# A change to a kernel

A Trainium2 kernel in Tile for eight cores. Each change is traced through the code before it is run; then its result is given, and at the end why.

## The inputs

From the reference program:

~~~python
D_MODEL = 1024
BATCH = 1
SEQ = 1024
DEPTH = 1
DEC_BATCH = 1
DEC_SEQ = 256
PAST_LEN = 128
D_MIX = D_MODEL
HEAD_DIM = 64
D_ATTN = D_MIX // 2
N_HEADS = D_ATTN // HEAD_DIM
N_KV_HEADS = 2
Q_PER_KV = N_HEADS // N_KV_HEADS
D_KV = N_KV_HEADS * HEAD_DIM
D_CONV = D_MIX - D_ATTN
CONV_WIDTH = 31
CONV_PAD = CONV_WIDTH // 2
D_IN = D_ATTN + 2 * D_KV + 2 * D_CONV
N_EXPERTS = 16
CAPACITY_FACTOR = 2
D_EXPERT = D_MODEL
GRID_W = 64
ROPE_THETA = 10000.0
ROPE_AXIS_DIM = HEAD_DIM // 2
Q_BLOCK = 128
EPS = 1e-6
kernel_name = "hybrid_conformer_axialgqa_ec_moe_encoder"
_drawn_inputs = setup_float32
def setup_float32(seed: int = 0) -> dict:
    key = jax.random.key(0)
    ks = jax.random.split(key, 24)
    f32 = jnp.float32
    nrm = lambda k, shape, sc: jax.random.normal(k, shape, f32) * sc
    D = D_MODEL
    return {
        "x_prompt": nrm(ks[0], (BATCH, SEQ, D), 1.0),
        "x_sample": nrm(ks[1], (DEC_BATCH, DEC_SEQ, D), 1.0),
        "c_prompt": nrm(ks[2], (BATCH, D), 1.0),
        "c_sample": nrm(ks[3], (DEC_BATCH, D), 1.0),
        "ada_w": nrm(ks[4], (DEPTH, D, 6 * D), 0.5 * D ** -0.5),
        "ada_b": nrm(ks[5], (DEPTH, 6 * D), 0.02),
        "norm_mix": 1.0 + nrm(ks[6], (DEPTH, D), 0.05),
        "w_in": nrm(ks[7], (DEPTH, D, D_IN), D ** -0.5),
        "q_norm": 1.0 + nrm(ks[8], (DEPTH, HEAD_DIM), 0.05),
        "k_norm": 1.0 + nrm(ks[9], (DEPTH, HEAD_DIM), 0.05),
        "conv_w": nrm(ks[10], (DEPTH, CONV_WIDTH, 1, D_CONV), CONV_WIDTH ** -0.5),
        "conv_b": nrm(ks[11], (DEPTH, D_CONV), 0.02),
        "conv_ln_g": 1.0 + nrm(ks[12], (DEPTH, D_CONV), 0.05),
        "conv_ln_b": nrm(ks[13], (DEPTH, D_CONV), 0.02),
        "w_out": nrm(ks[14], (DEPTH, D_MIX, D), D_MIX ** -0.5),
        "norm_ffn": 1.0 + nrm(ks[15], (DEPTH, D), 0.05),
        "w_router": nrm(ks[16], (DEPTH, D, N_EXPERTS), D ** -0.5),
        "w_gate": nrm(ks[17], (DEPTH, N_EXPERTS, D, D_EXPERT), D ** -0.5),
        "w_up": nrm(ks[18], (DEPTH, N_EXPERTS, D, D_EXPERT), D ** -0.5),
        "w_down": nrm(ks[19], (DEPTH, N_EXPERTS, D_EXPERT, D), D_EXPERT ** -0.5),
    }
def setup_float32(seed=0):
    import zlib
    import numpy as np
    out = dict(_drawn_inputs(seed))
    spreads = {}
    factors = {'ada_b': 3.94,
     'norm_mix': 6.786,
     'q_norm': 8.0,
     'k_norm': 8.0,
     'conv_b': 8.0,
     'conv_ln_g': 7.046,
     'conv_ln_b': 8.0,
     'norm_ffn': 5.212}
    for name, (base, spread) in spreads.items():
        noise = np.random.default_rng([zlib.crc32(name.encode()), seed]).standard_normal(out[name].shape)
        drawn = base * np.exp(spread * noise) if base else spread * noise
        out[name] = __import__('jax').numpy.asarray(drawn.astype(out[name].dtype))
    for name, factor in factors.items():
        out[name] = (out[name] * factor).astype(out[name].dtype)
    return out
def setup_inputs():
    return {k: jnp.asarray(v).astype(jnp.bfloat16) for k, v in setup_float32(0).items()}
~~~

## The kernel

This version passes the check below. Parts that the changes do not touch are left out, as marked.

~~~python
import numpy as np
from concourse import mybir
import concourse.bass as bass
from concourse.libnrt import PhysicalAddress, get_dma_mask_from_physical, logical_to_physical_core_id
from concourse.kernels.custom_comms.operand import DstId, remote_transfer
C8 = ("core_a", "core_b", "hbm")
BF, F32, F16, F32R, I32 = (mybir.dt.bfloat16, mybir.dt.float32, mybir.dt.float16,
                           mybir.dt.float32r, mybir.dt.int32)
A = mybir.AluOpType
AF = mybir.ActivationFunctionType
X = mybir.AxisListType.X
G8 = [list(range(8))]
# ... lines 13 to 38 left out
def _root_route(arm):
    rank = arm.logical % 8
    cores = [logical_to_physical_core_id(arm.logical - rank + r, arm.pa.node_id % 4, trn_type="TRN2") for r in range(8)]
    assert cores[rank] == arm.pa.phys
    masks = [[e for e in range(16) if get_dma_mask_from_physical(c, cores[0]) >> e & 1] for c in cores]
    root = PhysicalAddress.from_phys(cores[0])
    return rank, DstId(rid=root.rid, pnc=root.pnc), masks
def kernel(tc, ins, outs):
    nc = tc.nc
    V, S, T, P, SY = nc.vector, nc.scalar, nc.tensor, nc.gpsimd, nc.sync
# ... lines 49 to 67 left out
    def after(inst, on):
        tc.add_manual_dep(inst.ins, on.ins.name, SYNC, reason="stage the loads")
        return inst
    def exchange(*moves, turns=None):
        with tc.collective(replica_groups=G8, shared_outs=[m[0] for m in moves], sems=len(moves)) as cc:
            incs = [cc.remote_dma_broadcast_einops(o, i, remote_sem=s_, **{kind: pat})
                    for (o, i, kind, pat), s_ in zip(moves, cc.sems)]
            for m in turns or range(len(moves)):
                cc.wait_inc(cc.sems[m], incs[m], acquire=[moves[m][0]])
    A2A, AG = ("rearrange", "R p S f -> S p R f"), ("repeat", "R p f -> S p R f")
    with tc.sbuf_pool(name="wts", bufs=1) as wp, tc.sbuf_pool(name="per", bufs=1) as pp, \
            tc.tile_pool(name="dr", bufs=1, space=bass.MemoryType.DRAM) as dp, \
            tc.psum_pool(name="psa", bufs=1, reuse_waits="tile") as pa:
        wo = wp.tile([128, 8, 1024], BF, name="wo")
        wg = [wp.tile([128, 8, 1024], BF, name="wg0"), None]
        wu = [wp.tile([128, 8, 1024], BF, name="wu0"), None]
        wd = [None, None]
        xo = pp.tile([128, 1024], BF, name="xo")
# ... lines 86 to 88 left out
        identf = pp.tile([128, 128], F32, name="identf")
# ... lines 90 to 97 left out
        rows_p = [rows_pt[:, i] for i in range(4)]
        rows_s = [rows_st[:, i] for i in range(3)]
        mixT = pp.tile([128, 8, 160], F16, name="mixT")
        iota_s = pp.tile([128, 128], F16, name="iota_s")
        iota_a = pp.tile([128, 128], F16, name="iota_a")
        iota_t = pp.tile([128, 1024], F16, name="iota_t")
        eps = pp.tile([128, 1], F32, name="eps")
# ... lines 105 to 110 left out
        with tc.sbuf_pool(name="ph1", bufs=1) as q1:
            with tc.psum_pool(name="ps1", bufs=1, reuse_waits="tile") as psp:
# ... lines 113 to 142 left out
                SY.dma_start(out=ada1[:], in_=ins["ada_w"][0][:, 0:2048])
                SY.dma_start(out=xo[:], in_=ins["x_prompt"][0])
                SY.dma_start(out=xs[:], in_=ins["x_sample"][0])
                rows = q1.tile([74, 128], BF, name="rows")
                for a, n, nm in ((0, 8, "norm_mix"), (16, 48, "ada_b"), (8, 8, "norm_ffn"), (64, 4, "conv_ln_g"), (68, 4, "conv_ln_b")):
                    SY.dma_start(out=rows[a:a + n], in_=ins[nm][0].rearrange("(k p) -> k p", p=128))
                for i, nm in enumerate(("q_norm", "k_norm")):
                    SY.dma_start(out=rows[72 + i:73 + i].rearrange("p (h f) -> p h f", h=2),
# ... lines 151 to 153 left out
                SY.dma_start(out=wk[:], in_=wv[:, :, 512:768])
# ... lines 155 to 157 left out
                ada2 = wg[0][:, 0:4].rearrange("p a f -> p (a f)")
# ... lines 159 to 164 left out
                with tc.issue_after(idi.ins):
                    V.tensor_scalar(cl[:], rc[:], -40.0, None, op0=A.max)
                S.activation(cf[:], cl[:], AF.Exp, scale=-1.0)
                S.activation(cf[:], cf[:], AF.Ln, bias=1.0)
                sgi = S.activation(cf[:], cf[:], AF.Exp, scale=-1.0)
                V.tensor_tensor(sc[:], cf[:], rc[:], op=A.mult)
# ... lines 171 to 177 left out
                for c in range(0, 8, 4):
                    after(SY.dma_start(out=wq[:, c:c + 4], in_=wv[:, c:c + 4, 0:512]), modi)
                SY.dma_start(out=cst[:], in_=const_d[:, :])
                SY.dma_start(out=wrow[:], in_=ins["conv_w"][0].rearrange("w o c -> w (o c)"))
                SY.dma_start(out=rope[:], in_=rope_d[bass.ds(pid, 1), :, :, :].rearrange("o p a b -> p (o a) b"))
                for c in range(0, 8, 4):
                    SY.dma_start(out=wgt[:, c:c + 4], in_=wv[:, c:c + 4, 1280:1792])
                for c in range(0, 8, 4):
                    SY.dma_start(out=wvl[:, c:c + 4], in_=wv[:, c:c + 4, 768:1280])
                SY.dma_start(out=cbr[:], in_=bc(ins["conv_b"][0:1, :], [128, 64]))
                for c in range(2):
                    SY.dma_start(out=ada2[:, 2048 * c:2048 * c + 2048], in_=ins["ada_w"][0][:, 2048 + 2048 * c:4096 + 2048 * c])
                SY.dma_start(out=wr[:], in_=ins["w_router"][0].rearrange("(k p) e -> p k e", p=128))
                SY.dma_start(out=idxb[:], in_=idx_d[bass.ds(pid, 1), :, :].rearrange("o p c -> p (o c)"))
# ... lines 192 to 196 left out
                with tc.issue_after(sgi.ins):
                    S.activation(xn[:], xo[:], AF.Square, accum_out=ssq[:, 0:1])
                with tc.issue_after(modi.ins):
                    V.scalar_tensor_tensor(xns[:], xs[:], 1.0, xs[:], op0=A.mult, op1=A.mult, accum_out=ssq[0:32, 1:2])
                rsqrt(rst[:], rst[:], ssq[:], 1.0 / 1024)
                V.tensor_scalar(xn[:], xo[:], rst[:, 0:1], None, op0=A.mult)
                xni = V.tensor_scalar(xns[:], xs[:], rst[0:32, 1:2], None, op0=A.mult)
                pr_ = b1("prow", BF, 1024)
                T.transpose(pr_[:, 0:74], rows[:], identb[0:74, 0:74])
                with tc.issue_after(xni.ins):
# ... lines 207 to 211 left out
                for k in range(8):
                    T.transpose(pxv(k), xn[:, 128 * k:128 * k + 128], identf[:])
                for k in range(8):
                    pxi = T.transpose(pxs[:, 32 * k:32 * k + 32], xns[:, 128 * k:128 * k + 128], identf[0:32, 0:32])
                with tc.issue_after(pxi.ins):
# ... lines 217 to 219 left out
                P.tensor_copy(g2m[:], cst[:, 0:128])
                P.tensor_copy(hsr[:], cst[:, 128:256])
# ... lines 222 to 225 left out
                V.tensor_reduce(md1[:].rearrange("p a b -> p (a b)"), mall[:].rearrange("p r f -> p f r"), axis=X, op=A.add)
                V.tensor_tensor(md1[:], md1[:], bc(rcol[:, 16:32].unsqueeze(2), [128, 16, 2]), op=A.add)
                V.scalar_tensor_tensor(gs[:], md1[:, 8:16], 1.0, bc(rcol[:, 0:8].unsqueeze(2), [128, 8, 2]), op0=A.add, op1=A.mult)
# ... lines 229 to 231 left out
                for k in range(8):
                    if k < 4:
                        S.activation(hh[:, k, 0:128], pxv(k), AF.Identity, scale=gs[:, k, 0:1], bias=md1[:, k, 0:1])
                    else:
                        V.tensor_scalar(hh[:, k, 0:128], pxv(k), gs[:, k, 0:1], md1[:, k, 0:1], op0=A.mult, op1=A.add)
                pxs3 = pxs[:, 0:256].rearrange("p (k f) -> p k f", k=8)
                V.tensor_tensor(h32[:, :, 128:160], pxs3, bc(gs[:, :, 1:2], [128, 8, 32]), op=A.mult)
                V.tensor_tensor(h32[:, :, 128:160], h32[:, :, 128:160], bc(md1[:, 0:8, 1:2], [128, 8, 32]), op=A.add)
                V.tensor_copy(hh[:, :, 128:160], h32[:, :, 128:160])
                for k in range(8):
                    if k < 4:
                        V.tensor_scalar(h32[:, k, 0:128], pxv(k), gs[:, k, 0:1], md1[:, k, 0:1], op0=A.mult, op1=A.add)
                    else:
                        S.activation(h32[:, k, 0:128], pxv(k), AF.Identity, scale=gs[:, k, 0:1], bias=md1[:, k, 0:1])
                hli = V.tensor_tensor(hl[:, 0:4], h32[:, 0:4], hh[:, 0:4], op=A.subtract)
                V.tensor_tensor(hl[:, 4:8], h32[:, 4:8], hh[:, 4:8], op=A.subtract)
                def proj(dst, w, c0, part=2):
                    for k in range(8):
                        T.matmul(dst, lhsT=w[:, k, c0:c0 + 128], rhs=(hl if part == 1 else hh)[:, k],
# ... lines 251 to 255 left out
                RQ = q1.tile([128, 8, 2, 160], F32R, name="RQ")
                RQS = q1.tile([128, 2, 256], F32R, name="RQS")
                for t_ in (RQ[64:128].rearrange("p r a f -> p (r a f)"), RQS[64:128].rearrange("p a f -> p (a f)")):
                    P.memset(t_.bitcast(F32), 0.0)
                P.memset(RQ[64:65, :, 1].bitcast(F32), 1.0)
                P.memset(RQS[64:65, 1].bitcast(F32), 1.0)
                P.memset(wcol[:], 0.0)
                A2 = q1.tile([128, 1056 + 288], F16, name="A2")
                P.memset(A2[:], 0.0)
# ... lines 265 to 272 left out
                def project(i):
                    n, w, offs, gcol = parts[i]
                    for j, c0 in enumerate(offs):
                        for h in range(2):
                            proj(pz[i][:, 160 * j:160 * j + 160], w, c0, h)
                    V.tensor_scalar(fl(zq[i], n), pz[i][:, 0:160 * n], rcol[:, gcol:gcol + 1], None, op0=A.mult)
                    S.activation(fl(sq[i], n), pz[i][:, 0:160 * n], AF.Square)
                def rotate(i):
# ... lines 281 to 287 left out
                    V.tensor_tensor(t1[i][:, 0:n], zq[i][:, 0:n].bitcast(F32), bc(C_, [128, n, 160]), op=A.mult)
                    V.tensor_tensor(t2[i][:, 0:n], psw[:, 0:m].rearrange("p (b f) -> p b f", b=n), bc(S_, [128, n, 160]), op=A.mult)
                    V.tensor_tensor(t2[i][:, 0:n], t2[i][:, 0:n], t1[i][:, 0:n], op=A.add)
                    if i == 0:
                        V.tensor_tensor(t1[0][:, 0], t2[0][:, 0], rs[0][:, 0], op=A.mult)
                        for g in range(2):
                            P.tensor_copy(sqk[:, 4 * g:4 * g + 4, 1], bc(t1[0][64 * g:64 * g + 64, 0:1], [64, 4, 160]))
                    else:
                        for par in range(2):
                            hp = slice(64 * par, 64 * par + 64)
                            d0 = 4 * (i - 1) + par
                            qki_ = V.tensor_tensor(sqk[:, d0:d0 + 3:2, 0], t2[i][hp], rs[i][hp], op=A.mult)
# ... lines 300 to 302 left out
                with tc.issue_after(hli.ins):
                    V.tensor_copy(wcol[0:64], pw[0:64, 0:31:2])
                V.tensor_copy(wcol[64:128, 0:15], pw[0:64, 1:31:2])
                P.tensor_tensor(Wd[:], bc(cst[:, 384:448].unsqueeze(1), [128, 16, 64]), bc(wcol[:].unsqueeze(2), [128, 16, 64]), op=A.mult)
# ... lines 307 to 314 left out
                exchange((RQ[0:64].rearrange("p r a f -> p r (a f)"), sqk[:].rearrange("p r a f -> p r (a f)"), *A2A))
# ... lines 316 to 318 left out
                for i in range(2):
# ... lines 320 to 323 left out
                    S.activation(gci, gci, AF.Exp, scale=-1.0)
                    S.activation(gci, gci, AF.Ln, bias=1.0)
                    S.activation(gci, gci, AF.Exp, scale=-1.0)
                for i in range(2):
                    for j in range(2):
                        proj(pvl[i][:, 160 * j:160 * j + 160], wvl, 256 * i + 128 * j)
                    for par in range(2):
                        hp = slice(64 * par, 64 * par + 64)
                        V.tensor_tensor(sa[:, 4 * i + par:4 * i + par + 3:2], pvl[i][hp, 0:320].rearrange("p (b f) -> p b f", b=2),
                                        gc[hp, 2 * i:2 * i + 2], op=A.mult)
                vc = q1.tile([128, 1, 160], F16, name="vc")
                vai = S.copy(vc[:, 0], pv[:, 0:160])
                for g in range(2):
                    P.tensor_copy(sv[:, 4 * g:4 * g + 4], bc(vc[64 * g:64 * g + 64], [64, 4, 160]))
# ... lines 338 to 345 left out
                last = {}
                def seq(eng, fn, *a, **k):
                    if eng in last:
                        with tc.issue_after(last[eng].ins):
                            i_ = fn(*a, **k)
                    else:
                        i_ = fn(*a, **k)
                    last[eng] = i_
                    return i_
                Mt, Ot, Ct, fb = b1("Mt"), b1("Ot"), b1("Ct"), b1("fb")
# ... lines 356 to 366 left out
                P.memset(vaug[:, :, 64:65], 1.0)
                mv = q1.tile([128, 2, 2], F32, name="mv")
                P.memset(mv[:], 1.0)
                def score(t, c=0):
                    pS = b1("pS")
                    if t < 8:
                        seq("T", T.matmul, pS[:], lhsT=RQ[:, t, 0, 0:128], rhs=RQ[:, 4 * c:4 * c + 4, 1, 0:128], start=True, stop=True)
                        seq("V", V.tensor_reduce, mxh[:, t, c:c + 1], pS[:], axis=X, op=A.max)
                        if t % 2 and c:
                            seq("V", V.tensor_tensor, mx[:, t - 1:t + 1], mxh[:, t - 1:t + 1, 0], mxh[:, t - 1:t + 1, 1], op=A.max)
                    else:
                        seq("T", T.matmul, pS[:, 0:256], lhsT=RQS[:, 0, 128 * (t - 8):128 * (t - 8) + 128], rhs=RQS[:, 1], start=True, stop=True)
                        seq("V", V.tensor_reduce, mx[:, t:t + 1], pS[:, 0:256], axis=X, op=A.max)
                def maxrow(t0):
                    bk = Mt if t0 < 8 else Ct
# ... lines 382 to 388 stand in the diff
                def keys(t0, kt):
                    pr_t = t0 < 8
                    qs = RQ[:, t0:t0 + 2, 0, 0:128] if pr_t else RQS[:, 0]
                    pT_ = b1("pT")
                    for i in range(2):
                        kk = RQ[:, kt + i, 1, 0:128] if pr_t else RQS[:, 1, 128 * i:128 * i + 128]
                        seq("T", T.matmul, pT_[:, 256 * i:256 * i + 256], lhsT=kk, rhs=qs, start=True, stop=True)
                    pe = q1.tile([128, 2, 256], F16, name="pe", tag="pe", bufs=8)
                    pes[t0].append((kt, pe))
                    seq("S", S.activation, pe[:].rearrange("p a b -> p (a b)"), pT_[:], AF.Exp, scale=0.125)
# ... lines 399 to 406 stand in the diff
                                seq("T", T.matmul, pO[:, 65 * j:65 * j + 65], lhsT=pe[:, i, 128 * j:128 * j + 128],
                                    rhs=vaug[:, kt + i + (0 if pr_t else 8)], start=(kt + i == 0), stop=(kt + i == nk - 1))
                    rc_ = q1.tile([128, 2, 1], F32, name="rc_", tag="rc_", bufs=2)
                    ov = pO.rearrange("p (a f) -> p a f", a=2)
                    seq("V", V.reciprocal, rc_[:], ov[:, :, 64:65])
                    if pr_t:
                        return seq("V", V.tensor_tensor, mixa[:, t0:t0 + 2], ov[:, :, 0:64], bc(rc_[:], [128, 2, 64]), op=A.mult)
                    for s in range(4):
                        ps_ = slice(32 * s, 32 * s + 32)
                        r = seq("V", V.tensor_tensor, smixa[:, s::4], ov[ps_, :, 0:64], bc(rc_[ps_], [32, 2, 64]), op=A.mult)
                    return r
                def conv_steps():
                    for t in range(10):
                        dst = Ct[:, 64 * t:64 * t + 64] if t < 8 else fb[:, 64 * t - 512:64 * t - 448]
                        o = 128 * t if t < 8 else 1056 + 128 * (t - 8)
                        for i in range(16):
                            yield seq("T", T.matmul, dst, lhsT=A2[:, o + 2 * i:o + 2 * i + 128], rhs=Wd[:, i], start=(i == 0), stop=(i == 15))
                cgen = conv_steps()
                def conv(n):
                    for _ in range(n):
                        next(cgen)
                def vtrans():
# ... lines 429 to 431 left out
                    return seq("S", S.copy, vaug[:, :, 0:64], pvt[:, 0:640].rearrange("p (t f) -> p t f", t=10))
                for a in range(2):
                    P.tensor_copy(RQS[0:64, a].rearrange("p (r f) -> p r f", r=8), RQ[0:64, :, a, 128:160])
# ... lines 435 to 437 left out
                P.tensor_copy(vsm[:].rearrange("p (r f) -> p r f", r=8), RV[:, :, 128:160])
                pvt = Ot[:, 0:320].bitcast(F16)
                P.tensor_copy(A2[64:128, 14:1038], A2[0:64, 15:1039])
                P.tensor_copy(A2[64:128, 1070:1326], A2[0:64, 1071:1327])
                def stage(wt, src, c0, c1, on):
                    for i_ in wload(wt, src, c0, c1):
                        after(i_, on)
# ... lines 445 to 447 left out
                def modulation_rows():
                    seq("V", V.tensor_reduce, md[:].rearrange("p a b -> p (a b)"), mall2[:].rearrange("p r f -> p f r"), axis=X, op=A.add)
                    seq("V", V.tensor_tensor, md[:], md[:], bc(rcol[:, 32:64].unsqueeze(2), [128, 32, 2]), op=A.add)
                    seq("V", V.scalar_tensor_tensor, vec7[:, 1::4].rearrange("p s k -> p k s"), md[:, 16:24], 1.0,
                        bc(rcol[:, 8:16].unsqueeze(2), [128, 8, 2]), op0=A.add, op1=A.mult)
                    P.tensor_copy(vec7[:, 0::4].rearrange("p s k -> p k s"), md[:, 0:8])
                    P.tensor_copy(vec7[:, 2::4].rearrange("p s k -> p k s"), md[:, 8:16])
                    P.tensor_copy(vec7[:, 3], md[:, 24:32, 0])
                def modulation_bcast():
                    prw = Mt[0:56, 0:64].bitcast(F16)
                    seq("T", T.transpose, prw, vec7[:].rearrange("p a b -> p (a b)"), identh[:])
                    seq("S", S.copy, rowT[:], prw)
                    SY.dma_start(out=rd[:], in_=rowT[:])
                def rows_bcast(on):
                    for i in range(3):
                        after(SY.dma_start(out=rows_pt[:, i], in_=bc(rd[8 * i:8 * i + 8].rearrange("a b -> (a b)").unsqueeze(0), [128, 1024])), on)
                    for g in range(4):
                        SY.dma_start(out=rows_st[32 * g:32 * g + 32],
                                     in_=bc(rd[32:56].rearrange("(i g c) b -> g i (c b)", i=3, g=4)[g].unsqueeze(0), [32, 3, 256]))
                    SY.dma_start(out=rows_pt[:, 3], in_=bc(rd[24:32].rearrange("a b -> (a b)").unsqueeze(0), [128, 1024]))
# ... lines 468 to 477 left out
                def ln_scale():
                    seq("S", S.activation, rl[:], mv[:, :, 1], AF.Ln, bias=eps[:])
                    seq("S", S.activation, rl[:], rl[:], AF.Exp, scale=-0.5)
                def fill(n):
                    for _ in range(n):
                        seq("T", T.matmul, fb[:], lhsT=zz[:, 0:128], rhs=zz[:], start=True, stop=True)
                def ln_norm():
# ... lines 485 to 490 stand in the diff
                        for i in range(2):
                            c = 2 * h + i
                            seq("T", T.transpose, pyv[:, i, 0:128], yn[:, 128 * c:128 * c + 128], identh[:])
                            seq("T", T.transpose, pyv[:, i, 128:160], yns[:, 128 * c:128 * c + 128], identh[0:32, 0:32])
                        for i in range(2):
                            c = 2 * h + i
                            seq("V", V.tensor_scalar, yf[:, c], pyv[:, i], rcol[:, 64 + c:65 + c], rcol[:, 68 + c:69 + c], op0=A.mult, op1=A.add)
                        yh = ye_[:, 2 * h:2 * h + 2]
                        seq("V", V.tensor_scalar, yh, yf[:, 2 * h:2 * h + 2], -40.0, None, op0=A.max)
                        seq("S", S.activation, yh, yh, AF.Exp, scale=-1.0)
                        seq("S", S.activation, yh, yh, AF.Ln, bias=1.0)
                        seq("S", S.activation, yh, yh, AF.Exp, scale=-1.0)
# ... lines 503 to 516 stand in the diff
                conv(32), score(4, 1), keys(2, 0), score(5, 0)
                modulation_rows()
                conv(32), score(5, 1), keys(2, 2), values(0), score(6, 0)
                modulation_bcast()
                conv(32), score(6, 1), keys(2, 4), maxrow(4)
                conv(32), keys(2, 6), score(7, 0), score(8), score(9)
                seq("V", V.tensor_tensor, mixc[:], Ct[:].rearrange("p (a b) -> p a b", a=8), bc(cbr[:].unsqueeze(1), [128, 8, 64]), op=A.add)
                conv(32), keys(4, 0), score(7, 1), keys(4, 2)
                for s in range(4):
                    ps_ = slice(32 * s, 32 * s + 32)
                    smc = seq("V", V.tensor_tensor, smixc[:, s::4], fb[ps_, 0:128].rearrange("p (a f) -> p a f", a=2),
                              bc(cbr[ps_].unsqueeze(1), [32, 2, 64]), op=A.add)
                rows_bcast(smc)
                exchange((Rc[:], mixc[:], *A2A), (Rsc[:], smixc[:], *A2A))
                maxrow(8), keys(4, 4), maxrow(6), keys(4, 6)
                values(2)
                keys(8, 0), keys(6, 0), keys(6, 2)
                values(4)
                keys(6, 4), keys(6, 6)
                ln_stats(0)
                values(8)
# ... lines 538 to 545 stand in the diff
                for g in range(4):
                    P.tensor_copy(xos[32 * g:32 * g + 32], xs[:, 256 * g:256 * g + 256])
                po_ = [b1(f"po{c}") for c in range(2)]
                pos = b1("pos")
                def project_out(ss, c):
                    for s in ss:
                        seq("T", T.matmul, po_[c][:], lhsT=mixT[:, s, 0:128], rhs=wo[:, s, 512 * c:512 * c + 512], start=(s == 0), stop=(s == 7))
                def project_samples(ss):
                    for s in ss:
                        for g in range(4):
                            seq("T", T.matmul, pos[32 * g:32 * g + 32, 0:256], lhsT=mixT[:, s, 128:160], rhs=wo[:, s, 256 * g:256 * g + 256],
                                start=(s == 0), stop=(s == 7), tile_position=(0, 32 * g))
                pav = Ot[:, 0:320].bitcast(F16).rearrange("p (c f) -> p c f", c=4)
                for c in range(4):
                    seq("T", T.transpose, pav[:, c, 0:128], Ra[:].rearrange("p a b -> p (a b)")[:, 128 * c:128 * c + 128], identh[:])
# ... lines 561 to 574 stand in the diff
            def ps1(nm, dt=F32, n=512):
# ... lines 576 to 581 stand in the diff
            x1s = q2.tile([128, 256], F32, name="x1s")
            s2 = q2.tile([128, 4], F32, name="s2")
            s2p = q2.tile([128, 1], F32, name="s2p")
            jks = jk[:, 0:256]
            r2 = q2.tile([128, 2], F32, name="r2")
# ... lines 587 to 592 left out
            h2Ts = q2.tile([128, 8, 128], F16, name="h2Ts")
            P.memset(h2Ts[:], 0.0)
            seq("V", V.tensor_tensor, x1s[:], pos[:, 0:256], rows_s[0][:], op=A.mult)
            seq("V", V.tensor_tensor, x1s[:], x1s[:], xos[:], op=A.add)
# ... lines 597 to 616 stand in the diff
                seq("V", V.scalar_tensor_tensor, h2o[:, hc], ht[:, hc], r2[:, 0:1], rows_p[2][:, hc], op0=A.mult, op1=A.add)
            phs = ps1("phs", F16, 1024)
            for b in range(2):
                seq("T", T.transpose, phs[:, 128 * b:128 * b + 128], h2so[:, 128 * b:128 * b + 128], identh[:])
            seq("S", S.copy, h2Ts[:].rearrange("p (g b) t -> p b g t", b=2)[:, :, :, 0:32],
                phs[:, 0:256].rearrange("p (b g t) -> p b g t", b=2, g=4))
            for c in (0, 1):
                ph = ps1("ph", F16, 1024)
# ... lines 625 to 627 left out
                    seq("V", V.tensor_copy, h2T[:, 4:8].rearrange("p a b -> p (a b)"), ph[:, 0:512])
                else:
                    seq("S", S.copy, h2T[:, 0:4].rearrange("p a b -> p (a b)"), ph[:, 0:512])
            seq("S", S.copy, x1h[:].rearrange("p a b -> p (a b)"), x1)
            pl = ps1("pl")
            for k in range(8):
                seq("T", T.matmul, pl[:, 16:32], lhsT=h2Ts[:, k], rhs=wr[:, k], start=(k == 0), stop=(k == 7))
# ... lines 635 to 641 stand in the diff
            dum = q2.tile([128, 1], F32, name="dum")
            sm = q2.tile([128, 2], F32, name="sm")
            kx = q2.tile([128, 8, 4], F32, name="kx")
            lv = pl[:, 0:32].rearrange("p (i e) -> p i e", i=2)
            V.tensor_reduce(mm[:], lv, axis=X, op=A.max, negate=True)
            for i in range(2):
                ai = S.activation(af[:, i], lv[:, i], AF.Exp, bias=mm[:, i:i + 1], accum_out=sm[:, i:i + 1])
            with tc.issue_after(ai.ins):
                S.activation(dum[:], eps[:], AF.Silu)
            V.reciprocal(sm[:], sm[:])
            V.tensor_tensor(af[:], af[:], bc(sm[:].unsqueeze(2), [128, 2, 16]), op=A.mult)
# ... lines 653 to 657 left out
            ks = q2.tile([32, 8, 4], F32, name="ks")
# ... lines 659 to 663 left out
            exchange((h2a[:, :, 0:512], h2o[:, 0:512], *AG), (kr[:], kx[:], *A2A), (ks[:], kx[0:32], *A2A),
                     (h2a[:, :, 512:1024], h2o[:, 512:1024], *AG), (sd[:], h2so[:], "repeat", "R p f -> S R p f"), turns=(1, 2, 0, 3, 4))
            for g in range(4):
                with tc.issue_after(kxi.ins):
                    V.tensor_copy(x1n[:, 2 * g:2 * g + 2].rearrange("p a b -> p (a b)"), x1s[32 * g:32 * g + 32])
            kcs = q2.tile([128, 2, 2], F32, name="kcs")
            h2s = q2.tile([128, 2, 1024], F16, name="h2s")
# ... lines 671 to 677 stand in the diff
            rkv = [q2.tile([128, 8], F32, name=f"rkv{e}") for e in range(2)]
            ohs = q2.tile([128, 2, 2, 32], F16, name="ohs")
            gis = q2.tile([128, 2, 2, 2], F16, name="gis")
            rks = q2.tile([128, 2, 2], F32, name="rks")
            V.memset(rks[:], 0.0)
            xe = q2.tile([128, 2, 8, 160], F16, name="xe")
            sl_own = q2.tile([128, 2, 2], F32, name="sl_own")
            sls_own = q2.tile([32, 2, 2], F32, name="sls_own")
            krow = q2.tile([128, 2, 1024], F32, name="krow", tag="krow", bufs=1)
# ... lines 687 to 699 stand in the diff
            wd[1] = q2.tile([128, 8, 1024], BF, name="wd1")
            pks = ps1("pks")
            for e in range(2):
                for s in range(8):
                    T.transpose(pks[:, 256 * e + 32 * s:256 * e + 32 * s + 32], bc(ks[:, s, 2 + e:3 + e], [32, 128]), identf[0:32, 0:32])
            def compare(e, s):
                if s in ON_ACT[e]:
                    return S.activation(ja[:], krow[:, e], AF.Sign, scale=-1.0, bias=kr[:, s, e:e + 1], accum_out=rka[e][:, s:s + 1])
# ... lines 708 to 714 stand in the diff
                        prev = f_(*a_)
                    else:
                        with tc.issue_after(prev.ins):
                            prev = f_(*a_)
                return prev
            def gather(e):
                if e == 0:
                    b2_ = ps2("pxe0")
                    bk = [b2_[:, 0:512], b2_[:, 512:1024]] + [ps1("pxe")[:] for _ in range(2)]
                else:
                    b2_ = [ps2("pxe2") for _ in range(2)]
                    bk = [b2_[i // 2][:, 512 * (i % 2):512 * (i % 2) + 512] for i in range(4)]
                pv2 = [b_[:, 0:320].rearrange("p (a c) -> p a c", a=2) for b_ in bk]
                gm, lv_ = wm, lv
                for n, s in enumerate(order):
                    for k in range(8):
                      with tc.issue_after(gm.ins):
                        gm = T.matmul(pv2[k // 2][:, k % 2, 0:128], lhsT=h2a[:, s, 128 * k:128 * k + 128], rhs=oh[:, e, s],
# ... lines 733 to 738 left out
                for k2 in range(4):
                    cp = (S.copy if k2 % 2 else V.tensor_copy)
                    if e == 0 and k2 % 2:
                        with tc.issue_after(la.ins):
                            r.append(cp(xe[:, e, 2 * k2:2 * k2 + 2], pv2[k2]))
                    elif e == 0:
                        with tc.issue_after(lv_.ins):
                            r.append(cp(xe[:, e, 2 * k2:2 * k2 + 2], pv2[k2]))
                    else:
# ... lines 748 to 772 stand in the diff
                                          accum_out=rks[:, e, h:h + 1])
                    with tc.issue_after(lp.ins):
                        lp = P.tensor_scalar(ohs[:, e, h], iota_a[:, 0:32], 768.0, rks[:, e, h:h + 1], op0=A.subtract, op1=A.is_equal)
                return la, lp
            la, lp = sample_ranks(0, la, lp)
            with tc.issue_after(la.ins):
                la = S.copy(krow[:, 1], pk1[:])
            ca, cv = gather(0)
            la, lv = ca, cv
            def slots():
                for e in range(2):
                    V.tensor_copy(gi[:, e, :, 0], kr[:, :, e])
                    V.tensor_copy(gi[:, e, :, 1], tokc[:])
                    V.tensor_copy(gis[:, e, :, 0], kcs[:, :, e])
                    V.tensor_copy(gis[:, e, :, 1], tokc[:, 0:2])
                    pg = ps1("pg")
                    for s in range(8):
                        T.matmul(pg[:, 0:2], lhsT=oh[:, e, s], rhs=gi[:, e, s], start=(s == 0), stop=(s == 7))
# ... lines 791 to 794 left out
                stage(wd[1], ins["w_down"][0, 1], 0, 8, si)
# ... lines 796 to 800 left out
            def gate_up(e, hm=None, la=la, lp=lp):
                for f in range(8):
                    pgu = ps1("pgu")
                    for k in range(8):
                        T.matmul(pgu[:, 0:160], lhsT=wg[e][:, k, 128 * f:128 * f + 128], rhs=xe[:, e, k], start=(k == 0), stop=(k == 7))
                    for k in range(8):
                        m = T.matmul(pgu[:, 160:320], lhsT=wu[e][:, k, 128 * f:128 * f + 128], rhs=xe[:, e, k], start=(k == 0), stop=(k == 7))
                    sg = q2.tile([128, 160], F32, name="sg", tag="sg", bufs=2)
                    if e == 0 and f == 0:
                        hm = lv
                    with tc.issue_after(la.ins):
                        la = sgi2 = S.activation(sg[:], pgu[:, 0:160], AF.Silu)
                    with tc.issue_after(hm.ins):
                        hm = V.tensor_tensor(hid[e][:, f], pgu[:, 160:320], sg[:], op=A.mult)
                    if e == 0 and f < 4:
                        la = chain(la, [(compare, (1, 2 * f + 1))])
                        hm = chain(hm, [(compare, (1, 2 * f))])
                        lp = chain(lp, [(onehot, (1, 2 * f)), (onehot, (1, 2 * f + 1))])
                    if e == 0 and f == 4:
                        la, lp = sample_ranks(1, la, lp)
                    for _ in range(3 if e else 0):
                        hm = scatter(hm)
                return m, hm
            def down(e):
                pyd = ps2("pyd")
                for c in range(2):
# ... lines 827 to 829 left out
                    V.tensor_tensor(ys[e][:, 4 * c:4 * c + 4, 0:128], pyd[:, 512 * c:512 * c + 512].rearrange("p (r d) -> p r d", r=4),
                                    rows_p[3][:, 512 * c:512 * c + 512].rearrange("p (r d) -> p r d", r=4), op=A.mult)
                pys = ps1("pys")
# ... lines 833 to 836 left out
                V.tensor_tensor(ys[e][:, :, 128:160], pys[:, 0:256].rearrange("p (k c) -> p k c", k=8),
                                bc(g2s[:].unsqueeze(2), [128, 8, 32]), op=A.mult)
# ... lines 839 to 843 left out
            with tc.issue_after(gm.ins):
# ... lines 845 to 849 left out
            SY.dma_start(out=sls[:], in_=sls_d[:].rearrange("(h r) t x -> (r t) h x", h=2))
            Gh = [wg[0], wu[0]]
# ... lines 852 to 855 left out
            def scatter(prev=None):
                if not todo:
                    return prev
                with tc.issue_after(prev.ins):
                    return scatter1()
            def scatter1():
                p2, h, e = todo.pop(0)
                if e >= 16:
                    return V.tensor_scalar(Gs[:, p2, h], iota_t[:, 0:256], sls[:, h, 2 * p2 + 1:2 * p2 + 2], sls[:, h, 2 * p2:2 * p2 + 1],
                                           op0=A.is_equal, op1=A.mult)
                return V.tensor_scalar(Gv[h][:, e], iota_t[:, 512 * h:512 * h + 512], slv[:, e, 1:2], slv[:, e, 0:1],
                                       op0=A.is_equal, op1=A.mult)
            for _ in range(8):
                hm = scatter(hm)
            with tc.issue_after(hm.ins):
# ... lines 871 to 877 left out
            osl = q2.tile([128, 10, 128], BF, name="osl")
            sel4 = q2.tile([32, 4, 128], F16, name="sel4")
            P.memset(sel4[:], 0.0)
            for j in range(4):
                P.tensor_copy(sel4[:, j, 32 * j:32 * j + 32], identh[0:32, 0:32])
            oall = q2.tile([128, 10, 8, 128], BF, name="oall", tag="h2a", bufs=1)
            pf = [ps1(f"pf{i}") for i in range(4)]
            pfs = ps2("pfs")
            ysT = q2.tile([128, 2, 2, 128], F16, name="ysT")
            def sample_rows(e):
# ... lines 888 to 892 left out
                S.copy(ysT[:, e].rearrange("p a b -> p (a b)"), pyt[:, 0:256])
# ... lines 894 to 905 left out
            with tc.issue_after(dm.ins):
# ... lines 907 to 911 left out
            def finish_pair(i):
                V.tensor_tensor(osl[:, 2 * i:2 * i + 2], pf[i][:, 0:256].rearrange("p (a b) -> p a b", a=2), x1r[:, 2 * i:2 * i + 2], op=A.add)
            def pair(prev, i, e):
                with tc.issue_after(prev.ins):
                    m = prompt_sum(e, 2 * i)
                with tc.issue_after(m.ins):
                    return prompt_sum(e, 2 * i + 1)
            m = pair(pair(m0, 0, 0), 1, 0)
            with tc.issue_after(m.ins):
# ... lines 921 to 924 left out
            with tc.issue_after(m.ins):
                m = sample_rows(1)
            for i in range(2, 4):
                m = pair(pair(m, i, 0), i, 1)
                finish_pair(i)
                if i == 2:
# ... lines 931 to 951 stand in the diff
~~~

## The check

Each version is built for the chip and then run in the instruction-level simulator with its race detector on. The run must end, and the outputs must be finite and agree with the reference within bounds. A version can fail by a data race, a semaphore race, a deadlock, NaN or inf, wrong values, a read of memory that it has not written, or a refusal by the build. The simulator fills memory that was never written with NaN and refuses most reads of bytes that still belong to an earlier tile. Tile gives a tile its slot at its first write; tiles of one tag take their slots in the order in which the code first writes them, while other ready work may be reordered; a deadlock over slots is found when the kernel is built.

## Change 1, to the kernel above

~~~diff
--- before.py
+++ after.py
@@ -382,7 +382,7 @@
                     for j in range(2):
                         seq("T", T.transpose, bk[0:1, 256 + 128 * j:384 + 128 * j], mx[:, t0 + j:t0 + j + 1], identf[:])
                     if t0 < 8:
-                        seq("S", S.mul, RQ[64:65, t0:t0 + 2, 0, 0:128], bk[0:1, 256:512].rearrange("p (a b) -> p a b", a=2), -1.0)
+                        return seq("S", S.mul, RQ[64:65, t0:t0 + 2, 0, 0:128], bk[0:1, 256:512].rearrange("p (a b) -> p a b", a=2), -1.0)
                     else:
                         seq("S", S.mul, RQS[64:65, 0], bk[0:1, 256:512], -1.0)
                 pes = {t: [] for t in range(0, 10, 2)}
@@ -399,8 +399,7 @@
                 def values(t0):
                     pr_t = t0 < 8
                     nk = 8 if pr_t else 2
-                    slot = 130 * (t0 // 2 % 2) if t0 < 8 else 260
-                    pO = Ot[:, slot:slot + 130]
+                    pO = Ot[:, 130 * (t0 // 2 % 2):130 * (t0 // 2 % 2) + 130] if t0 < 8 else fb[:, 256:386]
                     for j in range(2):
                         for kt, pe in pes[t0]:
                             for i in range(2):
@@ -485,6 +484,7 @@
                     for i, (n, r_, y_) in enumerate(((128, Rc, yn), (32, Rsc, yns))):
                         seq("V", V.tensor_scalar, y_[:], r_[:].rearrange("p a b -> p (a b)"), mv[0:n, i, 0:1], rl[0:n, i:i + 1],
                             op0=A.subtract, op1=A.mult)
+                    return last["V"]
                 def ln_affine():
                     for h, bk in ((0, Ct), (1, Mt)):
                         pyv = bk[:, 0:160].bitcast(F16).rearrange("p (c f) -> p c f", c=2)
@@ -503,14 +503,14 @@
                 def ln_silu(h):
                     seq("V", V.tensor_tensor, mixT[:, 4 + 2 * h:6 + 2 * h], yf[:, 2 * h:2 * h + 2], ye_[:, 2 * h:2 * h + 2], op=A.mult)
                 score(0, 0), score(0, 1), score(1, 0), score(1, 1), score(2, 0), score(2, 1)
-                maxrow(0)
+                ready = maxrow(0)
+                stage(wo, ins["w_out"][0], 0, 8, ready)
+                stage(wg[0], ins["w_gate"][0, 0], 0, 8, ready)
                 score(3, 0)
                 keys(0, 0), keys(0, 2)
                 score(3, 1)
                 keys(0, 4)
                 vcp = vtrans()
-                stage(wo, ins["w_out"][0], 0, 8, vcp)
-                stage(wg[0], ins["w_gate"][0, 0], 0, 4, vcp)
                 score(4, 0)
                 keys(0, 6)
                 maxrow(2)
@@ -538,8 +538,8 @@
                 values(6)
                 ln_stats(1)
                 ln_scale()
-                fill(4)
-                ln_norm()
+                fill(5)
+                yni = ln_norm()
                 exchange((Ra[:], mixa[:], *A2A), (Rsa[:], smixa[:], *A2A))
                 ln_affine()
                 fill(2)
@@ -561,14 +561,14 @@
                     seq("T", T.transpose, pav[:, c, 128:160], Rsa[:].rearrange("p a b -> p (a b)")[:, 128 * c:128 * c + 128], identh[0:32, 0:32])
                 wcp = seq("V", V.tensor_copy, mixT[:, 0:4], pav)
                 ln_silu(0), ln_silu(1)
+                fill(2)
                 project_samples(range(4))
                 for c in range(2):
                     project_out(range(4), c)
                 project_samples(range(4, 8))
                 for c in range(2):
                     project_out(range(4, 8), c)
-                stage(wg[0], ins["w_gate"][0, 0], 4, 8, wcp)
-                stage(wu[0], ins["w_up"][0, 0], 0, 6, wcp)
+                stage(wu[0], ins["w_up"][0, 0], 0, 8, yni)
         with tc.sbuf_pool(name="ph2", bufs=1, reuse_waits="tile") as q2, tc.psum_pool(name="ps3", bufs=1, reuse_waits="tile") as psp:
             def ps2(nm):
                 return psp.tile([128, 1024], F32, name=nm, tag="b2", bufs=2)
@@ -576,6 +576,7 @@
                 return pa.tile([128, n], dt, name=nm, tag="b1", bufs=4)
             for nm, w_ in (("w_gate", wg), ("w_up", wu)):
                 w_[1] = q2.tile([128, 8, 1024], BF, name=nm + "1")
+            stage(wg[1], ins["w_gate"][0, 1], 0, 4, yni)
             xh = q2.tile([128, 2, 1024], F32, name="xh", tag="krow", bufs=1)
             x1, ht = xh[:, 0], xh[:, 1]
             jk = q2.tile([128, 1024], BF, name="jk", tag="ja", bufs=1)
@@ -597,20 +598,22 @@
             seq("S", S.activation, jks, x1s[:], AF.Square, accum_out=s2p[:])
             pss = ps1("pss")
             seq("T", T.matmul, pss[:, 0:1], lhsT=cst[:, 256:384], rhs=s2p[:], start=True, stop=True)
-            def rsqrt2(i, src):
-                seq("S", S.activation, r2[:, i:i + 1], src, AF.Ln, scale=1.0 / 1024, bias=eps[:])
+            def rsqrt2(i, src, bias):
+                seq("S", S.activation, r2[:, i:i + 1], src, AF.Ln, scale=1.0 / 1024, bias=bias)
                 seq("S", S.activation, r2[:, i:i + 1], r2[:, i:i + 1], AF.Exp, scale=-0.5)
-            for c in range(2):
-                hc = slice(512 * c, 512 * c + 512)
-                seq("V", V.tensor_tensor, x1[:, hc], po_[c][:], rows_p[0][:, hc], op=A.mult)
-                seq("V", V.tensor_tensor, x1[:, hc], x1[:, hc], xo[:, hc], op=A.add)
-                seq("S", S.activation, jk[:, hc], x1[:, hc], AF.Square, accum_out=s2[:, c:c + 1])
-                if c == 0:
-                    rsqrt2(1, pss[:, 0:1])
-                P.tensor_tensor(ht[:, hc], x1[:, hc], rows_p[1][:, hc], op=A.mult)
+            h0, h1 = slice(0, 512), slice(512, 1024)
+            seq("V", V.tensor_tensor, x1[:, h0], po_[0][:], rows_p[0][:, h0], op=A.mult)
+            P.tensor_tensor(x1[:, h0], x1[:, h0], xo[:, h0], op=A.add)
+            seq("V", V.tensor_tensor, x1[:, h1], po_[1][:], rows_p[0][:, h1], op=A.mult)
+            seq("V", V.tensor_tensor, x1[:, h1], x1[:, h1], xo[:, h1], op=A.add)
+            rsqrt2(1, pss[:, 0:1], eps[:])
+            seq("S", S.activation, jk[:, h0], x1[:, h0], AF.Square, accum_out=s2[:, 0:1])
+            seq("S", S.activation, s2[:, 3:4], s2[:, 0:1], AF.Identity, scale=1.0 / 1024, bias=eps[:])
+            seq("S", S.activation, jk[:, h1], x1[:, h1], AF.Square, accum_out=s2[:, 1:2])
+            rsqrt2(0, s2[:, 1:2], s2[:, 3:4])
+            seq("V", V.tensor_tensor, ht[:, h0], x1[:, h0], rows_p[1][:, h0], op=A.mult)
+            P.tensor_tensor(ht[:, h1], x1[:, h1], rows_p[1][:, h1], op=A.mult)
             seq("V", V.scalar_tensor_tensor, hts[:], x1s[:], r2[:, 1:2], rows_s[1][:], op0=A.mult, op1=A.mult)
-            seq("V", V.tensor_tensor, s2[:, 3:4], s2[:, 0:1], s2[:, 1:2], op=A.add)
-            rsqrt2(0, s2[:, 3:4])
             seq("V", V.tensor_tensor, h2so[:], hts[:], rows_s[2][:], op=A.add)
             for c in range(2):
                 hc = slice(512 * c, 512 * c + 512)
@@ -635,7 +638,7 @@
             for k in range(8):
                 seq("T", T.matmul, pl[:, 0:16], lhsT=h2T[:, k], rhs=wr[:, k], start=(k == 0), stop=(k == 7))
             fb2 = ps1("fb2")
-            for _ in range(12):
+            for _ in range(10):
                 seq("T", T.matmul, fb2[:], lhsT=zz[:, 0:128], rhs=zz[:], start=True, stop=True)
             af = q2.tile([128, 2, 16], F32, name="af")
             mm = q2.tile([128, 2], F32, name="mm")
@@ -671,7 +674,6 @@
             for s in range(8):
                 SY.dma_start(out=h2s[32 * (s % 4):32 * (s % 4) + 32, s // 4].rearrange("t (g f) -> t g f", g=4),
                              in_=sd[s].rearrange("(g t) f -> t g f", g=4))
-            krs = q2.tile([1, 512], F32, name="krs")
             oh = q2.tile([128, 2, 8, 128], F16, name="oh")
             gi = q2.tile([128, 2, 8, 2], F16, name="gi")
             rka = [q2.tile([128, 8], F32, name=f"rka{e}") for e in range(2)]
@@ -687,13 +689,15 @@
             jv = q2.tile([128, 1024], mybir.dt.uint8, name="jv")
             ja = q2.tile([128, 1024], BF, name="ja", tag="ja", bufs=1)
             ON_ACT = ((1, 3, 5, 7), (1, 3, 5, 7))
-            order = (0, 1, 2, 3, 5, 4, 7, 6)
+            order = (0, 1, 2, 3, 4, 5, 6, 7)
             pk0 = [ps1(f"pk0{i}") for i in range(2)]
             pk1 = ps2("pk1")
             for s in range(8):
                 T.transpose(pk0[s // 4][:, 128 * (s % 4):128 * (s % 4) + 128], bc(kr[:, s, 0:1], [128, 128]), identf[:])
             for s in range(8):
                 krc = T.transpose(pk1[:, 128 * s:128 * s + 128], bc(kr[:, s, 1:2], [128, 128]), identf[:])
+            for j in range(4):
+                V.tensor_copy(kcs[32 * j:32 * j + 32], ks[:, j::4, 2:4])
             la = S.copy(krow[:, 0, 0:512], pk0[0][:])
             V.tensor_copy(krow[:, 0, 512:1024], pk0[1][:])
             wd[0] = wo
@@ -708,7 +712,7 @@
                 return V.tensor_scalar(jv[:], krow[:, e], kr[:, s, e:e + 1], 0.0, op0=A.is_gt, op1=A.add, accum_out=rkv[e][:, s:s + 1])
             def onehot(e, s):
                 on_a = s in ON_ACT[e]
-                return (V if e == 0 and s < 2 else P).tensor_scalar(oh[:, e, s], (iota_a if on_a else iota_s)[:], (rka if on_a else rkv)[e][:, s:s + 1], None, op0=A.is_equal)
+                return (V if e == 0 and s not in (3, 5) else P).tensor_scalar(oh[:, e, s], (iota_a if on_a else iota_s)[:], (rka if on_a else rkv)[e][:, s:s + 1], None, op0=A.is_equal)
             def chain(prev, steps):
                 for f_, a_ in steps:
                     if prev is None:
@@ -748,25 +752,16 @@
                         r.append(cp(xe[:, e, 2 * k2:2 * k2 + 2], pv2[k2]))
                 return r[3], r[2]
             la = chain(la, [(compare, (0, s)) for s in (1, 3)])
-            with tc.issue_after(la.ins):
-                la = S.copy(krs[:], pks[0:1])
-            lv = chain(None, [(compare, (0, 0)), (onehot, (0, 0)), (onehot, (0, 1)), (compare, (0, 2)), (compare, (0, 4)), (compare, (0, 6))])
+            lv = chain(None, [(compare, (0, 0)), (onehot, (0, 0)), (onehot, (0, 1)), (compare, (0, 2)), (onehot, (0, 2)), (compare, (0, 4)),
+                              (onehot, (0, 4)), (compare, (0, 6)), (onehot, (0, 6))])
             la = chain(la, [(compare, (0, s)) for s in (5, 7)])
-            lp = chain(None, [(onehot, (0, s)) for s in order[2:]])
+            lv = chain(lv, [(onehot, (0, 7))])
+            lp = chain(None, [(onehot, (0, s)) for s in (3, 5)])
             wm = warm(ps1("wp_"), 3)
-            stage(wu[0], ins["w_up"][0, 0], 6, 8, wm)
-            stage(wg[1], ins["w_gate"][0, 1], 0, 8, wm)
             stage(wd[0], ins["w_down"][0, 0], 0, 8, wm)
+            stage(wg[1], ins["w_gate"][0, 1], 4, 8, wm)
             stage(wu[1], ins["w_up"][0, 1], 0, 8, wm)
             def sample_ranks(e, la, lp):
-                if not e:
-                    pkc = ps1("pkc")
-                    for e_ in range(2):
-                        for h in range(2):
-                            with tc.issue_after(wm.ins):
-                                T.transpose(pkc[:, 2 * h + e_:2 * h + e_ + 1], krs[0:1, 256 * e_ + 128 * h:256 * e_ + 128 * h + 128], identf[0:1, 0:1])
-                    with tc.issue_after(la.ins):
-                        la = S.copy(kcs[:].rearrange("p a b -> p (a b)"), pkc[:, 0:4])
                 for h in range(2):
                     with tc.issue_after(la.ins):
                         la = S.activation(ja[:, 0:256], pks[:, 256 * e:256 * e + 256], AF.Sign, scale=-1.0, bias=kcs[:, h, e:e + 1],
@@ -931,21 +926,22 @@
                     with tc.issue_after(m.ins):
                         m = sample_sum(1)
             V.tensor_copy(osl[:, 8:10], pfs[:, 0:256].rearrange("p (a b) -> p a b", a=2))
+            pieces = ((0, 2), (2, 2), (4, 2), (8, 2), (6, 2))
             o0 = outs[0].rearrange("b (t p) d -> p (b t) d", p=128)
             o1 = outs[1].rearrange("b (t p) d -> p (b t) d", p=128)
-            with tc.collective(replica_groups=G8, shared_outs=[oall[:]], sems=5) as cc:
+            with tc.collective(replica_groups=G8, shared_outs=[oall[:]], sems=len(pieces)) as cc:
                 for arm in tc.SwitchCoreId([mybir.EngineType.Pool], n=512):
                     rank, dst, masks = _root_route(arm)
                     eng = masks[rank]
-                    for i in range(5):
+                    for i, (t, n) in enumerate(pieces):
                         cc.remote_dma_fused([
-                            remote_transfer(dst_ids=[dst], dma_engine_mask=sum(1 << e for e in eng[j::2]), remote_sem=cc.sems[i].sem,
-                                            src=osl[:, 2 * i + j], dst=oall[:, 2 * i + j, rank])
-                            for j in range(2)])
+                            remote_transfer(dst_ids=[dst], dma_engine_mask=sum(1 << e for e in eng[j::n]), remote_sem=cc.sems[i].sem,
+                                            src=osl[:, t + j], dst=oall[:, t + j, rank])
+                            for j in range(n)])
                     if rank == 0:
-                        for i in range(5):
-                            cc.wait_inc(cc.sems[i], sum(len(m) for m in masks), acquire=[oall[:, 2 * i:2 * i + 2]])
+                        for i, (t, n) in enumerate(pieces):
+                            cc.wait_inc(cc.sems[i], sum(len(m) for m in masks), acquire=[oall[:, t:t + n]])
             with tc.If(pid == 0):
-                for i in range(5):
-                    (S if i % 2 else SY).dma_start(out=o0[:, 2 * i:2 * i + 2] if i < 4 else o1,
-                                                   in_=oall[:, 2 * i:2 * i + 2].rearrange("p t a b -> p t (a b)"))
+                for i, (t, n) in enumerate(pieces):
+                    (S if i % 2 else SY).dma_start(out=o0[:, t:t + n] if t < 8 else o1,
+                                                   in_=oall[:, t:t + n].rearrange("p t a b -> p t (a b)"))
~~~

### Trace

1. Hunks in order.
 - `maxrow` returns its S instruction when `t0 < 8`.
 - `values(8)` moves its PSUM output from `Ot[:, 260:390]` to `fb[:, 256:386]`.
 - `ln_norm` returns `last["V"]`.
 - Loads of `wo` and all of `wg[0]` are staged on `ready`, earlier than before.
 - `fill(4)` becomes `fill(5)`; a `fill(2)` is added before `project_samples`.
 - `wu[0]` is staged whole on `yni`; `wg[1]` 0:4 is staged right after its tile() call.
 - The x1/ht/rsqrt block is reordered, with `s2[:, 3:4]` as a bias; the fb2 loop drops from 12 to 10.
 - `krs` and `pkc` go; `kcs` is copied from `ks` by V. `order` becomes plain, and six one-hots of expert 0 go to V.
 - The output pieces go out in order 0, 2, 4, 8, 6.

2. `ready = maxrow(0)`: t0 = 0 takes the returning branch, so `ready` is an instruction. The other calls (2, 4, 6, 8) discard the result, so the None from `maxrow(8)` is harmless. `yni` is the `yns` tensor_scalar. `vcp` and `wcp` lose their readers; both names are still only assigned.

3. Does `values(8)` in `fb` destroy a partial sum? The conv generator yields 10 × 16 = 160 matmuls, and the printed calls are five `conv(32)`, which is 160, all before `values(8)`. The `fb` groups t = 8, 9 sit in columns 0:128 and are read by the four `smixc` adds, also earlier in code. The first matmul with start=True at column 256 clears bits over the whole 2 KiB bank, as the Trainium skill's PSUM page states, but nothing is still accumulating there. For j = 0, kt = 0 gives i = 0 start and i = 1 stop (nk = 2); then j = 1 starts at column 321. The j = 0 data stays, because only bits are cleared. 386 ≤ 512 columns, one bank.

4. Can a `fill` overwrite `fb[:, 256:386]` before V reads it? `fill(5)` comes after `values(6)`, `ln_stats(1)` and `ln_scale()`, so its write follows V's reciprocal and the four `smixa` multiplies in code. Tile tracks that write after read on the tile and adds the wait. The input `ov[ps_, :, 64:65]` and the slices are as before, on one PSUM input.

5. The added `fill(2)` keeps `fb` alive up to just before `project_samples`. Could `pos` or `po0` wait for its slot in a cycle? The allocator line of `b1` is left out. The fill precedes the first write of `pos` and of both `po_` in code, and depends only on `zz`, earlier uses of `fb` and, through `seq`, the T instruction before it, so it never needs those tiles. No cycle forms on either reading.

6. Early staging of `wg[0]` 0:8. `ada2` lives in `wg[0][:, 0:4]`. Is it read between the new and old stage points? The printed calls there are `score(3,..)`, `keys(0,..)` and `vtrans()`, which read RQ and the V data. The half 4:8 moves further, past all the `conv`, `score` and `values` calls; printed lines in that span name no `wg[0]` view. Whatever earlier view exists is read in earlier code, where the tracked write after read orders the DMA. Aliases in left-out lines cannot be checked.

7. `wo` moves by the same short span and is read first in `project_samples`, after the load in code. `wu[0]` 0:8 stays at its code position for rows 0:6; rows 6:8 come earlier, and the first printed readers are in `gate_up`. `wg[1]` 0:4 + 4:8 gives all eight rows before `gate_up(1)`.

8. Does the early `wg[1]` load hang SY? It is now the first write of a q2 tile, over q1 bytes, and waits for q1 tiles to be released. All q1 users stand earlier in code, including the SY loads of phase 1, so the wait points backwards. The tile's name is its own tag, so no slot is shared.

9. x1 block. V writes `x1[:, h0]` from PSUM; P adds `xo`, both in SBUF, so GpSimd never touches PSUM. V does both h1 steps. S: Square of h0 into `s2[:, 0:1]`, Identity gives s0/1024 + eps in `s2[:, 3:4]`, Square of h1 into `s2[:, 1:2]`, then Ln(s1/1024 + s0/1024 + eps) and Exp(−0.5·). This equals the old (s0 + s1)/1024 + eps. Every column read has been written, and the bias is a [128, 1] fp32 operand.

10. Is there a wait cycle among V, S and P here? V: x1 h0, x1 h1, add, `ht` h0 (waits P's add), `hts` (waits r2 column 1 from S). P: add h0, `ht` h1 (waits V). S: r2 column 1 needs only `pss`. All edges go forward. `h2o` reads `ht` halves after both are written.

11. `kcs` from `ks`. `ks[:, j::4, 2:4]` has s = j, j + 4, shape [32, 2, 2], matching `kcs[32j:32j+32]`. Old: `kcs[p, h, e]` = `pks[256e + 128h + p]`. With p = 32j + r, column 256e + 32(4h + j) + r holds `ks[r, 4h+j, 2+e]`. New: `kcs[32j+r, h, e]` = `ks[r, j+4h, 2+e]`. Equal for j = 0, j = 2 and j = 3. `ks` is acquired by exchange turn 2 before this, and starts 0, 32, 64, 96 are quadrant starts with a single input.

12. One-hots: V gets s = 0, 1, 2, 4, 6, 7; P gets 3, 5. All eight slots of `oh[:, 0]` are written once. On V, s = 1 and 7 read `rka`, produced by S compares that do not wait on V's later work; s = 2, 4, 6 follow their own compare. `chain(lv, ...)` and `chain(None, ...)` both return instructions. Expert 1 keeps P.

13. Removing `krs`/`pkc`: the wait S copy → T transpose → S copy disappears with its data; `kcs` now has V as writer, and S reads it as a bias through a tracked edge. One `b1` tile fewer leaves `pks`, `wp_` and two `pxe` for four slots. `pks` is still read by `sample_ranks` for e = 0 and 1. `order` still has eight entries, each once; the gather's flags are partly left out, but n still runs 0 to 7.

14. Output: per piece n = 2, `eng[0::2]` and `eng[1::2]` cover `eng`, so each semaphore gets the sum of `len(m)` from eight ranks, equal to the wait. Piece 3 is (8, 2), sending `osl[:, 8:10]`, written by V above, to `o1`; piece 4 is (6, 2), sent to `o0[:, 6:8]`. Sender, acquire and store use the same t.

15. Weighing: no printed line gives a fault. The riskiest new access is `values(8)` in the `fb` bank, closed by the five `conv(32)` and the `smixc` reads before it. The early `wg[0]` rows 4:8 rest on left-out aliases, which leaves some doubt. The forecast is a pass.

Verdict before the run: it passes the check (chance of passing: 83 in 100).

### Result

The version passed the check.

## Why change 1 passed

A near version read memory that it had not written, or went out of bounds:

~~~text
concourse.bass_interp.WorkerFailure: Worker process crashed during simulation: 1 (exit code 1), 2 (exit code 1), 3 (exit code 1), 4 (exit code 1), 5 (exit code 1), 6 (exit code 1), 7 (exit code 1), 8 (exit code 1)
Worker 1 raised RuntimeError: Attempt to read data for sbuf tensor rka0_1349 (id: 156) accessed memory that's potentially conflicting with
- RQS_314 (line 257, id: 63)
(The other workers' errors are in this exception's `raised`, and on stderr.)
~~~

From that version to this one:

~~~diff
--- before.py
+++ after.py
@@ -754,6 +754,7 @@
             la = chain(la, [(compare, (0, s)) for s in (1, 3)])
             lv = chain(None, [(compare, (0, 0)), (onehot, (0, 0)), (onehot, (0, 1)), (compare, (0, 2)), (onehot, (0, 2)), (compare, (0, 4)),
-                              (onehot, (0, 4)), (compare, (0, 6)), (onehot, (0, 6)), (onehot, (0, 7))])
+                              (onehot, (0, 4)), (compare, (0, 6)), (onehot, (0, 6))])
             la = chain(la, [(compare, (0, s)) for s in (5, 7)])
+            lv = chain(lv, [(onehot, (0, 7))])
             lp = chain(None, [(onehot, (0, s)) for s in (3, 5)])
             wm = warm(ps1("wp_"), 3)
~~~

The place that could most easily have broken is the one-hot of source 7, which this change moves from GpSimd to V. `onehot(0, 7)` takes `rka[0][:, 7:8]` as its scalar, because 7 is in `ON_ACT[0]`. The only writer of that column is `compare(0, 7)`, an S activation with `accum_out=rka[e][:, s:s + 1]`. The writer must therefore stand earlier in the code: a read takes its dependency from writes already traced.

Here `la = chain(la, [(compare, (0, s)) for s in (5, 7)])` comes first and `lv = chain(lv, [(onehot, (0, 7))])` after it. The earlier V one-hots also follow their writers: source 1 after the compares of (1, 3), and sources 0, 2, 4 and 6 each after its own compare in the same chain.

The near version ended the V chain with `(onehot, (0, 7))`, ahead of the compares of (5, 7). The read then had no earlier writer, and the message says that reading `rka0` conflicts with `RQS`, the earlier tile. The message does not name the column; the repair moves only `onehot(0, 7)`, whose read of `rka0` is column 7. The message gives the refusal; the write-before-read order comes from the code. In the kernel before the change, `lp = chain(None, [(onehot, (0, s)) for s in order[2:]])` also stood after both compares. The near version on a chip: not run.

The trace in hindsight. The forecast was right. Step 12 decided it, partly: it named S as the writer of `rka` for 1 and 7, but not that the compare of 7 precedes its one-hot in code. Step 15 named another access as riskiest.

False: step 1, "six one-hots of expert 0 go to V": four move (2, 4, 6, 7); 0 and 1 were there. Step 4, "The input `ov[ps_, :, 64:65]`": the multiplies read `ov[ps_, :, 0:64]`. Step 6, "past all the `conv`, `score` and `values` calls": six `score` calls, `score(0, 0)` to `score(2, 1)`, stand before the new stage point. Incomplete: step 11, "Equal for j = 0, j = 2 and j = 3", leaves out j = 1, for which its own formulas are equal too.

Steps 5 and 6 rested on left-out lines; the result settles both for the simulator.

To carry over. When an instruction moves to another engine's chain, find for each column it reads the writer on the other engine, and check that this writer stands earlier in the code, since a read traced first gets no dependency on it.
